# A change to a kernel

A Trainium2 kernel in raw Bass. Each change is traced through the code before it is run; then its result is given, and at the end why.

## The inputs

From the reference program:

~~~python
D_MODEL = 1024
BATCH = 1
SEQ = 512
DEPTH = 1
ROPE_THETA = 500000.0
EPS = 1e-6
Q_BLOCK = 128
NEG = -1e30
MLA_HEADS = 8
MLA_NOPE = 64
MLA_ROPE = 32
MLA_QK = MLA_NOPE + MLA_ROPE
MLA_V = 64
MLA_Q_LORA = 768
MLA_KV_LORA = 256
NSA_HEADS = 8
NSA_KV_GROUPS = 2
NSA_REP = NSA_HEADS // NSA_KV_GROUPS
NSA_HEAD = 64
NSA_ROT = NSA_HEAD // 4
CMP_LEN = 32
CMP_STRIDE = 16
CMP_HIDDEN = 256
SEL_LEN = 64
SEL_TOP = 8
SEL_Q_BLOCK = 64
WINDOW = 256
N_NSA_BRANCH = 3
FORCE_BONUS = 1e4
KV_W = NSA_KV_GROUPS * NSA_HEAD
N_BRANCH = 2
D_FF = -(-8 * D_MODEL // (3 * 256)) * 256
N_MOD = 6
IN_SIZES = (MLA_Q_LORA, MLA_KV_LORA, MLA_ROPE, NSA_HEADS * NSA_HEAD,
            KV_W, KV_W, KV_W, KV_W, KV_W, KV_W,
            NSA_HEADS * N_NSA_BRANCH, D_MODEL, D_MODEL)
D_IN = sum(IN_SIZES)
DEPTH_2 = 2
HEAD_DIM = 64
N_HEADS = D_MODEL // HEAD_DIM
N_HEADS_A = N_HEADS // 4
N_HEADS_B = N_HEADS // 4
N_HEADS_C = N_HEADS - N_HEADS_A - N_HEADS_B
WIDTH_A = N_HEADS_A * HEAD_DIM
def setup_inputs(seed=0):
    out = dict(first_inputs(seed))
    for name, value in second_inputs(seed + 1).items():
        if name != "x":
            out[name + "_2"] = value
    return out
def setup_inputs(seed=0):
    import zlib
    import numpy as np
    out = dict(_drawn_inputs(seed))
    spreads = {}
    factors = {'norm1_gain': 8.0,
     'mla_q_a_gain': 8.0,
     'mla_kv_a_gain': 8.0,
     'mla_q_gain': 8.0,
     'mla_k_gain': 8.0,
     'nsa_q_gain': 8.0,
     'nsa_kc_gain': 8.0,
     'nsa_ks_gain': 8.0,
     'nsa_kw_gain': 8.0,
     'cmp_pos_k': 8.0,
     'cmp_w1_k': 3.048,
     'cmp_w2_k': 3.172,
     'cmp_pos_v': 4.097,
     'norm2_gain': 7.092,
     'g_mix_2': 2.992,
     'lambda_k1_2': 4.108,
     'lambda_q2_2': 2.84,
     'g_diff_2': 42.848,
     'g_ffn_2': 7.945,
     'conv_b_2': 15.498,
     'g_final_2': 22.924}
    for name, (base, spread) in spreads.items():
        noise = np.random.default_rng([zlib.crc32(name.encode()), seed]).standard_normal(out[name].shape)
        drawn = base * np.exp(spread * noise) if base else spread * noise
        out[name] = __import__('jax').numpy.asarray(drawn.astype(out[name].dtype))
    for name, factor in factors.items():
        out[name] = (out[name] * factor).astype(out[name].dtype)
    return out
~~~

## The kernel

This version passes the check below. Parts that the changes do not touch are left out, as marked.

~~~python
import math
from contextlib import ExitStack
import numpy as np
import concourse.bass as bass
from concourse import mybir
D_MODEL, SEQ = 1024, 512
P = 128
KD = D_MODEL // P
TT = SEQ // P
LAYERS = 2
MLA_HEADS, MLA_NOPE, MLA_ROPE, MLA_V = 8, 64, 32, 64
MLA_QK = MLA_NOPE + MLA_ROPE
Q_LORA, KV_LORA = 768, 256
HEADS, GROUPS, HD = 8, 2, 64
REP = HEADS // GROUPS
# ... lines 16 to 38 left out
HALVED = N_UP - 4
OPERAND = {"M1": "A11", "M5": "S1", "M4": "A22", "M6": "S2", "M2": "A12", "M3": "S4", "M7": "S3"}
RING = 8
class Products:
    def __init__(self, n_slabs):
        self.order = []
        for n in range(n_slabs + 1):
            if n < n_slabs:
                self.order += [("M1", n), ("M5", n)]
            if n > 0:
                self.order.append(("M4", n - 1))
            if n < n_slabs - 1:
                self.order += [("M6", n), ("M2", n), ("M3", n), ("M7", n)]
            if n == n_slabs - 1:
                self.order += [("M6", n), ("M3", n), ("M7", n), ("M2", n)]
        self.at = {p: j for j, p in enumerate(self.order)}
        total = len(self.order)
        self.slot = [j % RING for j in range(total - 4)] + [4, 5, 6, 7]
        self.before, held = [], {}
# ... lines 58 to 60 left out
        self.after = {before: j for j, before in enumerate(self.before) if before is not None}
        self.free = [max(held[0], held[1]), max(held[2], held[3])]
        self.done, self.pool_low, self.dve_low = [], [], []
        done = pool = vec = 0
        for what, _ in self.order:
            done += what != "M4"
            vec += OPERAND[what] in ("S1", "S4")
            pool += OPERAND[what] in ("A11", "S2", "A12", "S3")
            self.done.append(done)
            self.pool_low.append(pool)
            self.dve_low.append(vec)
PRODUCTS = Products(HALVED)
# ... lines 73 to 95 left out
def build(nc, xT_d, slabs_d, ada_d, c_d, cols_d, rows_d, consts_d, strips_d, pos_d, cpos_d,
# ... lines 97 to 101 left out
    with ctx:
# ... lines 103 to 127 left out
        def at(name, offset, shape, dt=f32):
# ... lines 129 to 213 left out
        w_sums = [s_low[:, 0], s_low[:, 1]] + [aux[:, 1, 512 * i:512 * i + 512].rearrange("p (k f) -> p k f", k=4)
# ... lines 215 to 232 left out
        PS = ctx.enter_context(nc.psum_tensor("PS", [P, 8, 512], f32))
# ... lines 234 to 266 left out
        hi_done, slab_split, slab_used = sem("hi_done"), sem("slab_split"), sem("slab_used")
        zero_ready = sem("zero_ready")
        ada_loaded = [sem("ada_loaded0"), sem("ada_loaded1")]
        ada_used = sem("ada_used")
        arrived = {"pe": sem("pe_arrived"), "act": sem("act_arrived"), "dve": sem("dve_arrived")}
        x_ready, sq_ready, mean_ready, root_ready = sem("x_ready"), sem("sq_ready"), sem("mean_ready"), sem("root_ready")
        pair_ready = sem("pair_ready")
        part_ready, part_hi, part_low = sem("part_ready"), sem("part_hi"), sem("part_low")
        banks_drained, bank_done, bank_free = sem("banks_drained"), sem("bank_done"), sem("bank_free")
        act_low_ready, rotated, lam_summed = sem("act_low_ready"), sem("rotated"), sem("lam_summed")
        diff_sq, diff_sum, diff_root, diff_ready = sem("diff_sq"), sem("diff_sum"), sem("diff_root"), sem("diff_ready")
        up_drained, up_first = sem("up_drained"), sem("up_first")
        silu_ready, prod_ready, act_hi_ready = sem("silu_ready"), sem("prod_ready"), sem("act_hi_ready")
        gain_hi, gain_low = sem("gain_hi"), sem("gain_low")
        tok_sum, tok_root, tok_inv = sem("tok_sum"), sem("tok_root"), sem("tok_inv")
        conv_started, conv_ready = sem("conv_started"), sem("conv_ready")
        heads_sq, heads_sum, heads_root = sem("heads_sq"), sem("heads_sum"), sem("heads_root")
        latents_sq, latents_sum, latents_root = sem("latents_sq"), sem("latents_sum"), sem("latents_root")
        angles_ready, trig_ready = sem("angles_ready"), sem("trig_ready")
        stage_ready = sem("stage_ready")
        cmp_turned, cmp_act, cmp_dve, flat_ready = sem("cmp_turned"), sem("cmp_act"), sem("cmp_dve"), sem("flat_ready")
        cmp_hidden, hidden_ready = sem("cmp_hidden"), sem("hidden_ready")
        hidden_turned, hid_copied = sem("hidden_turned"), sem("hid_copied")
        cmp_out, cmp_taken, ck_root, ck_ready = sem("cmp_out"), sem("cmp_taken"), sem("ck_root"), sem("ck_ready")
        q_ready, ks_ready, kw_ready, sig_ready = sem("q_ready"), sem("ks_ready"), sem("kw_ready"), sem("sig_ready")
        nsa_turned, nsa_act, nsa_dve = sem("nsa_turned"), sem("nsa_act"), sem("nsa_dve")
        ck_turned, ckk_ready = sem("ck_turned"), sem("ckk_ready")
        c_scored, c_masked, c_shifted, c_probs = sem("c_scored"), sem("c_masked"), sem("c_shifted"), sem("c_probs")
        c_turned, c_copied_act, c_copied_dve = sem("c_turned"), sem("c_copied_act"), sem("c_copied_dve")
        c_valued, c_taken_act, c_taken_dve = sem("c_valued"), sem("c_taken_act"), sem("c_taken_dve")
        c_summed, latents_ready = sem("c_summed"), sem("latents_ready")
        latents_inv = sem("latents_inv")
        q_taken_act, q_taken_dve = sem("q_taken_act"), sem("q_taken_dve")
        kv_done, kv_taken = sem("kv_done"), sem("kv_taken")
        mla_sq, mla_sum, mla_root, mla_inv = sem("mla_sq"), sem("mla_sum"), sem("mla_root"), sem("mla_inv")
        mla_q_ready, mla_k_ready = sem("mla_q_ready"), sem("mla_k_ready")
        mla_turned, mla_act, mla_dve = sem("mla_turned"), sem("mla_act"), sem("mla_dve")
        attended, combined = sem("attended"), sem("combined")
        lam_ready = sem("lam_ready")
        early_hi, early_low, up_scaled = sem("early_hi"), sem("early_low"), sem("up_scaled")
        last_taken_act, last_taken_dve = sem("last_taken_act"), sem("last_taken_dve")
        turned = sem("turned")
        turned_act, turned_dve = sem("turned_act"), sem("turned_dve")
        scores_ready, scores_masked, probs_ready = sem("scores_ready"), sem("scores_masked"), sem("probs_ready")
        probsT_ready, copied_act, copied_dve = sem("probsT_ready"), sem("copied_act"), sem("copied_dve")
        pv_done, out_used = sem("pv_done"), sem("out_used")
        x_shifted = sem("x_shifted")
        plain_first, plain_silu, plain_done = sem("plain_first"), sem("plain_silu"), sem("plain_done")
        w_summed, op_hi, op_pool_low, op_dve_low = sem("w_summed"), sem("op_hi"), sem("op_pool_low"), sem("op_dve_low")
        op_used, snapped = sem("op_used"), sem("snapped")
        c11_taken, c12_taken, c21_taken, c22_taken = (sem("c11_taken"), sem("c12_taken"), sem("c21_taken"),
                                                      sem("c22_taken"))
        gates_silu, pair_done, b_hi_ready, b_low_ready = (sem("gates_silu"), sem("pair_done"), sem("b_hi_ready"),
                                                          sem("b_low_ready"))
        stored = sem("stored")
        UP0 = N_IN + N_TAIL + N_QB + N_KVB + N_GATE + N_OM + N_ON + N_WOUT
        HALVED0 = UP0 + N_UP - HALVED
        F_HALVED = N_UP - HALVED
# ... lines 325 to 335 stand in the diff
            return raw[:, (HALVED0 + n) % 2, :].rearrange("p (k f) -> p k f", k=KD)
        def halves_of(n):
            return g_all[:, n // 2 % 2] if n % 2 == 0 else a_all[:, F_HALVED + n - 1:F_HALVED + n + 1, :]
        block = ctx.enter_context(nc.Block())
        @block.sync
        def _(sp):
            def load_first_ada(k):
                for u in (0, 1):
                    sp.dma_start(first_row(k, u), ada_d[KD * u + k]).then_inc(ada_first_loaded[k], 16)
            def load_slab(slot, n):
                src = slabs_d[n] if isinstance(n, int) else slabs_d[ds(n, 1)].rearrange("o p f -> (o p) f")
                sp.dma_start(raw[:, slot, :], src).then_inc(slab_loaded[slot], 16)
            def load_ada(slot, n, home):
                sp.dma_start(home[:, slot, :], ada_d[n]).then_inc(ada_loaded[slot], 16)
            def row_column(name):
                a = ROWS[name][0]
                return rows_d[a:a + MLA_NOPE].rearrange("(p o) -> p o", o=1)
            sp.dma_start(crow[:], c_d.partition_broadcast(P)).then_inc(crow_loaded, 16)
            sp.dma_start(xT[:], xT_d).then_inc(x_loaded, 16)
            for dst, src in ((consts[:], consts_d), (cols[:], cols_d)):
                sp.dma_start(dst, src).then_inc(const_loaded, 16)
            for k in (0, 1, 2):
                load_first_ada(k)
            load_slab(0, 2)
            for k in (3, 4):
                load_first_ada(k)
            load_slab(1, 3)
            for k in (5, 6, 7):
                load_first_ada(k)
            for dst, src in ((rows[:], rows_d.partition_broadcast(P)), (strip2[:], strips_d[0]),
                             (posi[:, 0:2 * TT], pos_d), (posi[0:N_CMP, TT * 2:TT * 2 + 1], cpos_d),
                             (posi[N_CMP:N_PAIR, TT * 2:TT * 2 + 1], cpos_d),
                             (q_cols[0:MLA_NOPE, 0:1], row_column("mla_q")),
                             (q_cols[0:MLA_NOPE, 1:2], row_column("mla_k")),
                             (cmpp[:], cmpp_d), (cmpw2[:], cmpw2_d)):
                sp.dma_start(dst, src).then_inc(rest_loaded, 16)
            def two_slabs(i):
                for s in (0, 1):
                    sp.wait_ge(slab_split, 2 * i + (s - 1))
                    load_slab(s, 2 * i + s)
            def some_ada(o, part, home, first=None, ks=range(KD)):
                for k in ks:
                    if o + k >= 2:
                        sp.wait_ge(ada_used, o + k - 1)
                    if first and k < 2:
                        sp.wait_ge(*first)
                    load_ada(k % 2, KD * part + k, home)
            for s in (0, 1):
                sp.wait_ge(slab_split, s + 1)
                load_slab(s, s)
            gates0 = (N_IN + N_TAIL + N_QB + N_KVB) // 2
            with sp.Fori(2, gates0) as i:
                two_slabs(i)
            two_slabs(gates0)
            two_slabs(gates0 + 1)
            some_ada(0, 3, ada_late, first=(mla_q_ready, 1))
            some_ada(KD, 2, aux, first=(attended, 1), ks=range(4))
            gates2 = 2 * gates0 + 4
# ... lines 394 to 415 left out
        def _(pool):
# ... lines 417 to 422 left out
            def split(slot, n, nth, first=False, piece=SLAB, size=SLAB):
# ... lines 424 to 431 left out
                for c in cuts:
                    low = nc.gpsimd.tensor_tensor(w_lo[:, slot, c], raw[:, slot, c], w_hi[:, slot, c].bitcast(f32),
                                                  ALU.subtract)
                low.then_inc(slab_split, 1)
            def halved_low():
                for j, (what, n) in enumerate(PRODUCTS.order):
                    name = OPERAND[what]
                    if name in ("S1", "S4"):
                        continue
                    if name == "A22":
                        pool.wait_ge(w_summed, 4 * n + 4)
                    pool.wait_ge(op_hi, j + 1)
                    nc.gpsimd.tensor_tensor(ring_slot(w_lo, j), operand(j), ring_slot(w_hi, j).bitcast(f32), ALU.subtract
                                            ).then_inc(slab_split if name == "A22" else op_pool_low, 1)
                own.skipped += HALVED + 1
            def split_first(n):
                pool.wait_ge(slab_loaded[n], 16)
                cuts = [slice(a, a + PIECE) for a in range(0, SLAB, PIECE)]
                def low(j):
                    pool.wait_ge(piece_hi, 4 * n + j + 1)
                    nc.gpsimd.tensor_tensor(w_lo[:, n, cuts[j]], raw[:, n, cuts[j]], w_hi[:, n, cuts[j]].bitcast(f32),
                                            ALU.subtract).then_inc(piece_split, 1)
# ... lines 454 to 466 left out
            def rotate(x, tmp, n):
# ... lines 468 to 478 left out
                nc.gpsimd.tensor_tensor(x1, a, b, ALU.subtract)
# ... lines 480 to 528 left out
            for n in [mlp0] + [mlp0 + N_UP + N_DOWN + layer * PER_LAYER + first for layer in range(LAYERS)
# ... lines 530 to 534 left out
                if n == mlp0:
                    for k in (n + 2, n + 3):
                        pool.wait_ge(hi_done, k + 1)
                        nc.gpsimd.tensor_tensor(w_lo[:, k % 2, :], raw[:, k % 2, :], w_hi[:, k % 2, :].bitcast(f32),
                                                ALU.subtract).then_inc(slab_split, 1)
                    halved_low()
                    at = HALVED0 + HALVED
                    pool.wait_ge(op_hi, len(PRODUCTS.order) + 2)
                    for u in (0, 1):
                        cut = slice(512 * u, 512 * u + 512)
                        if u:
                            pool.wait_ge(op_dve_low, PRODUCTS.dve_low[-1] + 1)
                        low = nc.gpsimd.tensor_tensor(w_lo[:, 0, cut], raw[:, 0, cut], w_hi[:, 0, cut].bitcast(f32),
                                                      ALU.subtract)
# ... lines 549 to 726 left out
        def _(pe):
# ... lines 728 to 874 left out
                    for s in (1, 2):
                        one((par + s) % 2, 2 * i + (base + s), 4 * i + 2 * s, False, False)
                for s in (N_DOWN - 2, N_DOWN - 1):
                    if s == N_DOWN - 1:
                        pe.wait_ge(act_low_ready, at_.ffn)
                    one((par + s) % 2, base + s, 2 * s, False, s == N_DOWN - 1)
                at_.slab += N_DOWN
            def project_halves(t):
                base, par = at_.slab, at_.slab % 2
                def bank_ready(b):
                    if b > 3:
                        pe.wait_ge(c11_taken, HALVED)
                    elif b > 1:
                        pe.wait_ge(c12_taken, HALVED if b == 2 + (HALVED - 1) % 2 else HALVED - 1)
                    else:
                        pe.wait_ge(c21_taken, HALVED if b == (HALVED - 1) % 2 else HALVED - 1)
                for s in range(N_DOWN):
                    pe.wait_ge(slab_split, base + s + 1)
                    if s == 0:
                        pe.wait_ge(b_low_ready, 2)
                    slab_features((par + s) % 2, 2, 1024, lambda k: b_hi[:, 2 * s + k, :], lambda k: b_lo[:, 2 * s + k, :],
                                  lambda b: b, s == 0, s == N_DOWN - 1,
                                  ready=(lambda k: pe.wait_ge(b_low_ready, 2 * s + k + 1)) if s else None,
                                  bank_ready=bank_ready if s == 0 else None,
                                  order=(4, 6, 7, 0, 2, 3, 5, 1) if s == 0 else range(KD) if s == N_DOWN - 1 else None,
                                  banks_signal=s == N_DOWN - 1)
                at_.slab += N_DOWN
            def up_halves():
                ready = part_waits()
                for half in (0, 1):
                    for u in (0, 1):
                        n = at_.slab + 2 * half + u
                        feature_slab_fill(n % 2, 2 * half + u, n, f_hi, f_lo, ready if half == u == 0 else None,
                                          plain_first)
                f4 = {"11": (0, 0), "12": (0, 256), "21": (4, 0), "22": (4, 256)}
                def moving(what, k):
                    if what in ("M1", "M2", "M3"):
                        k0, q0 = f4[{"M1": "11", "M2": "21", "M3": "22"}[what]]
                        return (f_hi[:, k0 + k, q0:q0 + 256], f_lo[:, k0 + k, q0:q0 + 256])
                    i = {"M5": 0, "M6": 1, "M7": 2, "M4": 3}[what]
                    return xs_hi[i][:, k, :], xs_lo[i][:, k, :]
                for j, (what, n) in enumerate(PRODUCTS.order):
                    if what == "M4":
                        pe.wait_ge(slab_split, HALVED0 + n + 1)
                        pe.wait_ge(c22_taken, n + 1)
                    elif what in ("M5", "M3"):
                        pe.wait_ge(op_dve_low, PRODUCTS.dve_low[j])
                    else:
                        pe.wait_ge(op_pool_low, PRODUCTS.pool_low[j])
                    if n == 0 and what in ("M5", "M6", "M7", "M4"):
                        pe.wait_ge(part_low, at_.part + {"M5": 1, "M6": 3, "M7": 2, "M4": 4}[what])
                    if what == "M1":
                        if n < 2:
                            pe.wait_ge(plain_done, n + 1)
                        if n >= 2:
                            pe.wait_ge(c21_taken, n - 1)
                    if what == "M5":
                        if n < 2:
                            pe.wait_ge(plain_done, n + 1)
# ... lines 934 to 946 stand in the diff
                        first = what in ("M1", "M5", "M2") and k == 0
                        nc.tensor.matmul(out, wh[:, k, :], xh, start=first, stop=False, skip_group_check=True)
                        nc.tensor.matmul(out, wh[:, k, :], xl, start=False, stop=False, skip_group_check=True)
                        last = nc.tensor.matmul(out, wl[:, k, :], xh, start=False, stop=k == 3, skip_group_check=True)
                    last.then_inc(slab_used if what == "M4" else op_used, 1)
                at_.part += 4
                at_.slab += N_UP
            def feature_slab_fill(slot, quarter, n, hi, lo, ready=None, first_signal=None, bank_ready=None):
                pe.wait_ge(slab_split, n + 1)
                slab_features(slot, 8, 256, lambda k: hi[:, k, :], lambda k: lo[:, k, :],
                              lambda b: 2 * quarter + b, True, True, ready=ready, bank_ready=bank_ready,
                              order=(0, 1) if first_signal and not ready else None, first_signal=first_signal)
            def gates():
                ready, par = part_waits(), at_.slab % 2
                for q in range(4):
                    if q >= 2:
                        pe.wait_ge(turned_dve, at_.turn_d - (2 if q == 2 else 0))
                    feature_slab_fill((par + q) % 2, q, at_.slab + q, g_hi, g_lo, ready if q == 0 else None)
                for q in range(4):
                    pe.wait_ge(banks_drained, at_.drain + q + 1)
                    feature_slab_fill((par + q) % 2, q, at_.slab + 4 + q, g_hi, g_lo)
                at_.slab += N_GATE
                at_.drain += N_GATE
            def early_pair(base, layer):
                def bank_free_of(b):
                    if b == 0:
                        pe.wait_ge(pair_ready, at_.pairs + 1)
                    else:
                        pe.wait_ge(x_ready, at_.x + 2)
                feature_slab_fill(base % 2, 0, base, u_hi, u_lo,
                                  lambda k: pe.wait_ge(early_low, KD * layer + k + 1), up_first, bank_free_of)
                squares_mean(t3, 4)
                at_.x += KD
                feature_slab_fill((base + 1) % 2, 1, base + 1, u_hi, u_lo, None, up_first)
            def ffn_up(early=None):
                base, par, drained = at_.slab, at_.slab % 2, at_.ffn
                ready = part_waits()
                def pair(i, half, guarded):
                    for u in (0, 1):
                        if guarded:
                            pe.wait_ge(act_low_ready, 4 * i + (drained + 2 * half - 2))
                        feature_slab_fill((par + u) % 2, 2 * half + u, 4 * i + (base + 2 * half + u), f_hi, f_lo,
                                          ready if not guarded and half == u == 0 else None, up_first)
                if early is None:
                    pair(0, 0, False)
                    pair(0, 1, False)
                else:
                    early_pair(base, early)
                    for u in (0, 1):
                        feature_slab_fill((par + u) % 2, 2 + u, base + 2 + u, f_hi, f_lo, ready if u == 0 else None,
                                          up_first)
                with pe.Fori(1, FB // 4) as i:
                    pair(i, 0, True)
                    pair(i, 1, True)
                pair(FB // 4, 0, True)
                at_.slab += N_UP
                at_.ffn += FB
            def turn(items, split=False, bank0=0, ready=None):
                counts = None if split else turned_counts(items)
# ... lines 1006 to 1370 left out
        def _(act):
# ... lines 1372 to 1622 left out
            at_.slab = N_IN + N_TAIL
            at_.slab += N_QB + N_KVB
            high_parts(t2, g_hi, mod[:, 0:KD])
            turn_split_high(om_splits, bank0=4)
            for q in range(N_GATE):
                act.wait_ge(slab_used, at_.slab + q + 1)
                A(gate[:, 2 * q:2 * q + 2, :], PS[:, 2 * (q % 4):2 * (q % 4) + 2, :],
                  ACT.Sigmoid).then_inc(banks_drained, 1)
            turn_split_high(on_splits)
            for k in range(KD):
                act.wait_ge(part_ready, at_.part + k + 1)
                A(m_hi[:, k, :], PS[:, k, :] if k < 2 else mrg[:, k, :], ACT.Copy).then_inc(part_hi, 1)
            at_.part += KD
            at_.slab += N_GATE + N_OM + N_ON + N_WOUT
            def early_parts(t, gain):
                A(small[:, 8:9], eps_c, ACT.Sqrt)
                for k in range(KD):
                    act.wait_ge(x_ready, at_.x + k + 1)
                    A(PS[:, k, :] if k in (0, 2, 4) else t[:, k, :], xT[:, k, :], ACT.Square).then_inc(sq_ready, 1)
                    A(u_hi[:, k, :], xT[:, k, :], ACT.Copy, scale=gain[:, k:k + 1]).then_inc(early_hi, 1)
                at_.x += KD
                at_.norms += 1
                act.wait_ge(mean_ready, at_.norms)
                at_.roots += 1
                A(t[:, KD, :], PS[:, 4, :], ACT.Sqrt, bias=eps_c).then_inc(root_ready, 1)
                high_parts(t, f_hi)
            def mlp_halves():
                shift = mod[:, 3 * KD:4 * KD]
                norm(t3, f_hi, shift)
                for k in range(KD):
                    act.wait_ge(part_low, at_.part - KD + k + 1)
                    A(t3[:, k, :], t3[:, k, :], ACT.Identity, bias=shift[:, k:k + 1]).then_inc(x_shifted, 1)
                def whole_high(n):
                    act.wait_ge(slab_loaded[n % 2], 16 * (n // 2) + 16)
                    act.wait_ge(slab_split, n)
                    act.wait_ge(slab_used, n - 1)
                    A(w_hi[:, n % 2, :], raw[:, n % 2, :], ACT.Copy).then_inc(hi_done, 1)
                whole_high(HALVED0 - 2)
                for n, i in enumerate((0, 2, 1, 3)):
                    act.wait_ge(part_ready, at_.part + n + 1)
                    A(xs_hi[i][:], x_sums[i][:], ACT.Copy).then_inc(part_hi, 1)
                at_.part += 4
                def plain(f):
                    half, b = divmod(f, 2)
                    if b == 0:
                        act.wait_ge(plain_first, 2 * half + 1)
                    else:
                        act.wait_ge(slab_used, at_.slab + 2 * half + 1)
                    if f > 0:
                        act.wait_ge(plain_done, f)
                    A(g_one[:], PS[:, 4 * half + b, :], ACT.Silu).then_inc(plain_silu, 1)
                def high(j):
                    what, n = PRODUCTS.order[j]
                    name = OPERAND[what]
                    before = PRODUCTS.before[j]
                    if before is None:
                        act.wait_ge(slab_used, HALVED0 - 1 + j // 4)
                    elif PRODUCTS.order[before][0] == "M4":
                        act.wait_ge(slab_used, HALVED0 + PRODUCTS.order[before][1] + 1)
# ... lines 1682 to 1688 stand in the diff
                def b_high(f):
                    if f < F_HALVED:
                        act.wait_ge(plain_done, f + 1)
                    else:
                        act.wait_ge(pair_done, HALVED // 2 if f > 15 else (f - F_HALVED) // 2 + 1)
                    A(b_hi[:, f, :], a_all[:, f, :], ACT.Copy).then_inc(b_hi_ready, 1)
                plain(0)
                whole_high(HALVED0 - 1)
                plain(1)
                for j in range(4):
                    high(j)
                plain(2)
                plain(3)
                for j in range(4, RING - 1):
                    high(j)
                for p, (what, n) in enumerate(PRODUCTS.order):
                    to = halves_of(n)
                    if what == "M4":
                        act.wait_ge(slab_used, HALVED0 + n + 1)
                        A(to[:, 1, 0:256], PS[:, n % 2, 0:256], ACT.Copy).then_inc(c21_taken, 1)
                        if n % 2 == 0:
                            act.drain()
                            act.wait_ge(c12_taken, n + 1)
                            act.wait_ge(c22_taken, n + 1)
                            A(to, to, ACT.Silu).then_inc(gates_silu, 1)
                    if what == "M1":
                        if n % 2 == 0 and n >= 4:
                            act.wait_ge(pair_done, n // 2 - 1)
                        act.wait_ge(op_used, PRODUCTS.done[p])
                        A(to[:, 0, 0:256], PS[:, n % 2, 0:256], ACT.Copy).then_inc(snapped, 1)
                    if what == "M5":
                        act.wait_ge(op_used, PRODUCTS.done[p])
                        A(to[:, 1, 256:512], PS[:, 2 + n % 2, 0:256], ACT.Copy).then_inc(snapped, 1)
                    if what == "M6":
                        act.wait_ge(op_used, PRODUCTS.done[p])
                        A(to[:, 0, 256:512], PS[:, n % 2, 0:256], ACT.Copy).then_inc(snapped, 1)
                    if p == 0:
                        high(RING - 1)
                    if p in PRODUCTS.after:
                        high(PRODUCTS.after[p])
                    if what == "M5" and n == HALVED - 1:
                        b_high(0)
                        b_high(1)
                    if p == PRODUCTS.free[0]:
                        act.wait_ge(slab_loaded[0], 16 * ((HALVED0 + HALVED) // 2) + 16)
                        act.wait_ge(slab_used, HALVED0 + HALVED - 1)
                        for u in (1, 0):
                            act.wait_ge(op_used, PRODUCTS.done[PRODUCTS.free[u]])
                            A(w_hi[:, 0, 1024 * u:1024 * u + 1024], raw[:, 0, 1024 * u:1024 * u + 1024], ACT.Copy
                              ).then_inc(op_hi, 1)
                for f in range(2, FB):
                    b_high(f)
                at_.slab += N_UP + N_DOWN
            def mlp(layer):
                early_parts(t3, col("ffn", layer * KD, KD))
                fill0, f0 = at_.slab, at_.ffn
                def filled(i, half, b, slabs):
                    if b == 0:
                        act.wait_ge(up_first, 4 * i + (f0 + 2 * half + slabs))
# ... lines 1748 to 1827 left out
        def _(dve):
# ... lines 1829 to 1831 left out
            def then(_ins):
                dve.drain()
            def low_part(k, t, hi, lo, shift=None):
                dve.wait_ge(part_hi, at_.part + k + 1)
                if shift is None:
                    V.tensor_tensor(lo[:, k, :], t[:, k, :], hi[:, k, :].bitcast(f32), ALU.subtract
                                    ).then_inc(part_low, 1)
                else:
                    V.scalar_tensor_tensor(out=lo[:, k, :], in0=t[:, k, :], scalar=shift[:, k:k + 1],
                                           in1=hi[:, k, :].bitcast(f32), op0=ALU.add, op1=ALU.subtract
# ... lines 1842 to 1866 left out
            def residual(n, t, factor=None, gained=None, early=None, layer=None):
                at_.slab += n
                low0 = KD * at_.mixes
                def gained_low(k):
                    dve.wait_ge(gain_hi, low0 + k + 1)
                    V.scalar_tensor_tensor(out=f_lo[:, k, :], in0=xT[:, k, :], scalar=gained[:, k:k + 1],
                                           in1=f_hi[:, k, :].bitcast(f32), op0=ALU.mult, op1=ALU.subtract
                                           ).then_inc(gain_low, 1)
                def early_part(k):
                    dve.wait_ge(early_hi, KD * layer + k + 1)
                    V.scalar_tensor_tensor(out=u_lo[:, k, :], in0=xT[:, k, :], scalar=early[:, k:k + 1],
                                           in1=u_hi[:, k, :].bitcast(f32), op0=ALU.mult, op1=ALU.subtract
# ... lines 1879 to 1918 left out
            def turn_split_low(items, bank0=0):
                for n, (_, hi, lo, gain) in enumerate(items):
                    dve.wait_ge(turned_act, at_.turn_a + n + 1)
                    V.scalar_tensor_tensor(out=lo, in0=PS[:, (bank0 + n) % 8, :], scalar=1.0 if gain is None else gain,
                                           in1=hi.bitcast(f32), op0=ALU.mult, op1=ALU.subtract
# ... lines 1924 to 1929 left out
            def reduce_angles(ang, k, cosv, sinv):
                magic = 1.5 * 2.0 ** 23
                then(V.tensor_scalar(k, ang, 1.0 / (2 * math.pi), magic, ALU.mult, ALU.add))
                then(V.tensor_scalar(k, k, magic, None, ALU.subtract))
# ... lines 1934 to 1939 left out
            def rotate(x1, x2, cosv, sinv, tmp, n):
# ... lines 1941 to 1948 left out
                V.tensor_tensor(x1, a, b, ALU.subtract)
# ... lines 1950 to 2053 left out
            def first_low(k):
                dve.wait_ge(part_hi, k + 1)
                V.scalar_tensor_tensor(out=h_lo[:, k, :], in0=PS[:, 5, :], scalar=sh1[:, k:k + 1],
                                       in1=h_hi[:, k, :].bitcast(f32), op0=ALU.add, op1=ALU.subtract
# ... lines 2058 to 2175 left out
            V.tensor_tensor(mv, mv, mn3.unsqueeze(3).to_broadcast([P, REP * TT, GROUPS, N_CMP]), ALU.subtract
# ... lines 2177 to 2182 left out
            s4 = sums.rearrange("p (r t g) -> p r t g", r=REP, t=TT)
            then(V.tensor_tensor(s4, s4, const("rowvalid").unsqueeze(1).unsqueeze(3)
# ... lines 2185 to 2246 left out
            attend(nsa_jobs + mla_jobs, (ring_n,), s_banks=3, also=mla_also)
            meet()
            dve.wait_ge(inv_kept, 1)
            scaled(t2, g_hi, g_lo, inv_rms[:], sc1, sh1)
            turn_split_low(om_splits, bank0=4)
            modulate_more(KD, 2, aux, crow[:])
            modulate_more(2 * KD, 4, aux, crow[:])
            turn_split_low(on_splits)
            V.tensor_copy(aux[:, 0, :], crow[:])
            then(V.tensor_tensor(mod[:, 2 * KD:5 * KD], mod[:, 2 * KD:5 * KD], col("ada_b", 2 * KD, 3 * KD), ALU.add))
            then(V.scalar_tensor_tensor(out=sc2, in0=sc2, scalar=1.0, in1=col("norm2", 0, KD), op0=ALU.add,
                                        op1=ALU.mult))
            at_.slab = N_IN + N_TAIL + N_QB + N_KVB + N_GATE + N_OM
            def gate_mla(k):
                V.tensor_tensor(mrg[:, k, :], PS[:, k, :], gate[:, k, :], ALU.mult).then_inc(bank_free, 1)
            def merged_low(k, total):
                dve.wait_ge(part_hi, at_.part + k + 1)
                V.tensor_tensor(m_lo[:, k, :], total, m_hi[:, k, :].bitcast(f32), ALU.subtract).then_inc(part_low, 1)
            def gate_nsa(k):
                o = PS[:, k, :]
                V.tensor_tensor(o, o, gate[:, KD + k, :], ALU.mult)
                dve.drain()
                V.tensor_tensor(o if k < 2 else mrg[:, k, :], o, mrg[:, k, :], ALU.add).then_inc(part_ready, 1)
                if k == 1:
                    for j in (0, 1):
                        merged_low(j, PS[:, j, :])
                        dve.drain().then_inc(bank_free, 1)
                if k > 1:
                    dve.drain().then_inc(bank_free, 1)
            dve.wait_ge(banks_drained, N_IN // 2 + 1 + N_GATE)
            banks(gate_mla)
            at_.slab += N_ON
            banks(gate_nsa)
            for k in range(2, KD):
                merged_low(k, mrg[:, k, :])
            at_.part += KD
            residual(N_WOUT, t3, gt1)
            def mlp_halves():
                norm(t3, f_hi, f_lo, sc2, sh2)
                dve.wait_ge(x_shifted, KD)
                b11, b12, b21, b22 = (t3[:, k:k + 4, q:q + 256] for k in (0, 4) for q in (0, 256))
                x1, x2, x3, x4 = x_sums
                V.tensor_tensor(x1[:], b12, b11, ALU.subtract).then_inc(part_ready, 1)
                then(V.tensor_tensor(x3[:], b22, b12, ALU.subtract).then_inc(part_ready, 1))
                then(V.tensor_tensor(x2[:], b22, x1[:], ALU.subtract).then_inc(part_ready, 1))
                V.tensor_tensor(x4[:], b21, x2[:], ALU.subtract).then_inc(part_ready, 1)
                for n, i in enumerate((0, 2, 1, 3)):
                    dve.wait_ge(part_hi, at_.part + n + 1)
                    V.tensor_tensor(xs_lo[i][:], x_sums[i][:], xs_hi[i][:].bitcast(f32), ALU.subtract
                                    ).then_inc(part_low, 1)
                at_.part += 4
                def plain(f):
                    half, b = divmod(f, 2)
                    if b == 0:
                        dve.wait_ge(plain_first, 2 * half + 2)
                    else:
                        dve.wait_ge(slab_used, at_.slab + 2 * half + 2)
                    dve.wait_ge(plain_silu, f + 1)
                    V.tensor_tensor(a_all[:, f, :], g_one[:], PS[:, 4 * half + 2 + b, :], ALU.mult).then_inc(plain_done, 1)
# ... lines 2306 to 2320 stand in the diff
                    V.tensor_tensor(ring_slot(w_lo, j), operand(j), ring_slot(w_hi, j).bitcast(f32), ALU.subtract
                                    ).then_inc(op_dve_low, 1)
                def used(what, n):
                    dve.wait_ge(op_used, PRODUCTS.done[PRODUCTS.at[what, n]])
                def take_22(n):
                    used("M7", n)
                    to = halves_of(n)[:, 1, 256:512]
                    V.tensor_tensor(to, PS[:, n % 2, 0:256], to, ALU.add).then_inc(c22_taken, 1)
# ... lines 2329 to 2335 stand in the diff
                    to = halves_of(n)[:, 0, 256:512]
                    V.tensor_tensor(to, PS[:, 2 + n % 2, 0:256], to, ALU.add).then_inc(c12_taken, 1)
                def multiply(i):
                    dve.wait_ge(gates_silu, i + 1)
                    dve.wait_ge(c21_taken, 2 * i + 2)
                    dve.drain()
                    to = halves_of(2 * i + 1)
                    V.tensor_tensor(to, halves_of(2 * i), to, ALU.mult).then_inc(pair_done, 1)
                def b_low(f):
                    dve.wait_ge(b_hi_ready, f + 1)
                    V.tensor_tensor(b_lo[:, f, :], a_all[:, f, :], b_hi[:, f, :].bitcast(f32), ALU.subtract
                                    ).then_inc(b_low_ready, 1)
                plain(0)
                plain(1)
                sums(0)
                low("M5", 0)
                plain(2)
                plain(3)
                low("M3", 0)
                for n in range(HALVED):
                    if n > 0:
                        take_22(n - 1)
                    if n + 1 < HALVED:
                        sums(n + 1)
                        low("M5", n + 1)
                    if n > 0 and n % 2 == 0:
                        multiply(n // 2 - 1)
                    if n + 1 < HALVED:
                        take_11(n)
                        low("M3", n + 1)
                        take_12(n)
                b_low(0)
                b_low(1)
                take_12(HALVED - 1)
                take_22(HALVED - 1)
                dve.wait_ge(op_hi, len(PRODUCTS.order) + 1)
                V.tensor_tensor(w_lo[:, 0, 1024:2048], raw[:, 0, 1024:2048], w_hi[:, 0, 1024:2048].bitcast(f32),
                                ALU.subtract).then_inc(op_dve_low, 1)
                take_11(HALVED - 1)
                for f in range(2, 8):
                    b_low(f)
                multiply(HALVED // 2 - 1)
                for f in range(8, FB):
                    b_low(f)
                at_.slab += N_UP
                modulate_more(3 * KD, 5, ada_last, aux[:, 0, :])
                then(V.tensor_tensor(gt2, gt2, col("ada_b", 5 * KD, KD), ALU.add))
                residual(N_DOWN, t4, gt2, col("mix", 0, KD))
            def mlp(layer):
                norm(t3, f_hi, f_lo, col("ffn", layer * KD, KD))
                f0 = at_.ffn
                def one(i, half, b):
                    f = 4 * i + (2 * half + b)
                    n = 4 * i + (f0 + 2 * half + b + 1)
                    g = PS[:, 4 * half + b, :]
                    dve.drain()
                    dve.wait_ge(conv_started, 4 * i + (at_.conv + 2 * half + b + 1))
                    for tap in (1, 0):
                        for t, bank, fb in ((tg, 4 * half + b, 0), (tv, 4 * half + 2 + b, FB)):
# ... lines 2395 to 2406 left out
                    V.tensor_tensor(a_lo[:, ds(f, 1), :], g.unsqueeze(1), a_hi[:, ds(f, 1), :].bitcast(f32), ALU.subtract
# ... lines 2408 to 2432 left out
            for layer in range(LAYERS):
# ... lines 2434 to 2465 left out
                then(V.tensor_tensor(lam_c, small[:, 5:6], small[:, 4:5], ALU.subtract))
                then(V.tensor_scalar(lam_c, lam_c, LAM_INIT[layer], None, ALU.subtract))
# ... lines 2468 to 2473 left out
                def o2_low(n, i):
                    dve.wait_ge(turned_act, at_.turn_a + n + 1)
                    V.tensor_tensor(o2_splits[i][2], PS[:, 3, :], o2_splits[i][1].bitcast(f32), ALU.subtract
# ... lines 2477 to 2588 left out
~~~

## The check

Each version is built for the chip and then run in the instruction-level simulator with its race detector on. The run must end, and the outputs must be finite and agree with the reference within bounds. A version can fail by a data race, a semaphore race, a deadlock, NaN or inf, wrong values, a read of memory that it has not written, or a refusal by the build. The simulator fills memory that was never written with NaN and refuses most reads of bytes that still belong to an earlier tile.

## Change 1, to the kernel above

~~~diff
--- before.py
+++ after.py
@@ -325,11 +325,15 @@
         def ring_slot(t, j):
             slot = PRODUCTS.slot[j]
             return t[:, slot // 4, 512 * (slot % 4):512 * (slot % 4) + 512].rearrange("p (k f) -> p k f", k=4)
+        def sum_of(i, n):
+            if i in (2, 3) or n == 0:
+                return w_sums[i - 1]
+            return PS[:, 6 if i == 1 else 7, :].rearrange("p (k f) -> p k f", k=4)
         def operand(j):
             what, n = PRODUCTS.order[j]
             name = OPERAND[what]
             if name[0] == "S":
-                return w_sums[int(name[1]) - 1]
+                return sum_of(int(name[1]), n)
             r, c = int(name[1]) - 1, int(name[2]) - 1
             return slab_blocks(n)[:, 4 * c:4 * c + 4, 128 * r:128 * r + 128]
         def slab_blocks(n):
@@ -934,13 +938,13 @@
                         if n >= 2:
                             pe.wait_ge(c12_taken, n - 1)
                     if what == "M2":
-                        if n < 4:
-                            pe.wait_ge(plain_done, 3 + n % 2)
-                        if n >= 4:
-                            pe.wait_ge(c11_taken, n - 3)
+                        if n < 2:
+                            pe.wait_ge(plain_done, 3 + n)
+                        if n >= 2:
+                            pe.wait_ge(c11_taken, n - 1)
                     if what in ("M6", "M3", "M7"):
                         pe.wait_ge(snapped, 3 * n + {"M6": 1, "M3": 2, "M7": 3}[what])
-                    out = PS[:, 4 + n % 4 if what == "M2" else 2 + n % 2 if what in ("M5", "M3") else n % 2, 0:256]
+                    out = PS[:, 4 + n % 2 if what == "M2" else 2 + n % 2 if what in ("M5", "M3") else n % 2, 0:256]
                     wh, wl = ring_slot(w_hi, j), ring_slot(w_lo, j)
                     for k in range(4):
                         xh, xl = moving(what, k)
@@ -1682,7 +1686,7 @@
                     else:
                         act.wait_ge(op_used, PRODUCTS.done[before])
                     if name[0] == "S":
-                        act.wait_ge(w_summed, 4 * n + {"S1": 1, "S3": 2, "S2": 3, "S4": 4}[name])
+                        act.wait_ge(w_summed, 4 * n + {"S1": 2, "S2": 2, "S4": 3, "S3": 4}[name])
                     else:
                         act.wait_ge(slab_loaded[(HALVED0 + n) % 2], 16 * ((HALVED0 + n) // 2) + 16)
                     A(ring_slot(w_hi, j), operand(j), ACT.Copy).then_inc(op_hi, 1)
@@ -2306,15 +2310,17 @@
                 def sums(n):
                     w = slab_blocks(n)
                     a11, a12, a21, a22 = (w[:, k:k + 4, f:f + 128] for f in (0, 128) for k in (0, 4))
-                    s1, s2, s3, s4 = w_sums
+                    s1, s2, s3, s4 = (sum_of(i, n) for i in (1, 2, 3, 4))
                     dve.wait_ge(slab_loaded[(HALVED0 + n) % 2], 16 * ((HALVED0 + n) // 2) + 16)
                     dve.drain()
-                    V.tensor_tensor(s1, a21, a22, ALU.add).then_inc(w_summed, 1)
+                    then(V.tensor_tensor(s1, a21, a22, ALU.add).then_inc(w_summed, 1))
+                    if n > 0:
+                        dve.wait_ge(op_pool_low, PRODUCTS.pool_low[PRODUCTS.at["M6", n - 1]])
+                    then(V.tensor_tensor(s2, s1, a11, ALU.subtract).then_inc(w_summed, 1))
+                    V.tensor_tensor(s4, a12, s2, ALU.subtract).then_inc(w_summed, 1)
                     if n > 0:
                         dve.wait_ge(op_pool_low, PRODUCTS.pool_low[PRODUCTS.at["M7", n - 1]])
-                    then(V.tensor_tensor(s3, a11, a21, ALU.subtract).then_inc(w_summed, 1))
-                    then(V.tensor_tensor(s2, s1, a11, ALU.subtract).then_inc(w_summed, 1))
-                    V.tensor_tensor(s4, a12, s2, ALU.subtract).then_inc(w_summed, 1)
+                    V.tensor_tensor(s3, a11, a21, ALU.subtract).then_inc(w_summed, 1)
                 def low(what, n):
                     j = PRODUCTS.at[what, n]
                     dve.wait_ge(op_hi, j + 1)
@@ -2329,7 +2335,7 @@
                 def take_11(n):
                     used("M2", n)
                     to = halves_of(n)[:, 0, 0:256]
-                    V.tensor_tensor(to, PS[:, 4 + n % 4, 0:256], to, ALU.add).then_inc(c11_taken, 1)
+                    V.tensor_tensor(to, PS[:, 4 + n % 2, 0:256], to, ALU.add).then_inc(c11_taken, 1)
                 def take_12(n):
                     used("M3", n)
                     dve.wait_ge(snapped, 3 * n + 3)
~~~

### Trace

1. The hunks in order.
- Hunk 1: new `sum_of(i, n)`. S2, S3 and all sums of n = 0 stay in `w_sums` (SBUF). For n ≥ 1, S1 moves to `PS[:, 6, :]` and S4 to `PS[:, 7, :]`. `operand(j)` calls it.
- Hunk 2: TensorE's M2 output goes from bank `4 + n % 4` to `4 + n % 2`; its waits become `plain_done` 3 + n for n < 2 and `c11_taken` n − 1 otherwise.
- Hunk 3: ScalarE's `w_summed` thresholds become S1: 2, S2: 2, S4: 3, S3: 4.
- Hunk 4: VectorE's `sums(n)` writes in the order s1, s2, s4, s3, with a new `op_pool_low` wait on M6 of n − 1 and a drain after s1.
- Hunk 5: `take_11` reads bank `4 + n % 2`.

2. Product order, by hand: j = 0 M1,0; 1 M5,0; 2 M6,0; 3 M2,0; 4 M3,0; 5 M7,0; 6 M1,1; 7 M5,1; 8 M4,0; 9 M6,1; 10 M2,1; 11 M3,1; 12 M7,1; 13 M1,2; 14 M5,2; 15 M4,1.

3. Legality. The view is 128 × 4 × 128 four-byte values, 2 KiB, exactly one bank. The Trainium skill, PSUM — Partial Sum Buffer, states that GpSimd has no PSUM access, that a VectorE instruction takes at most one PSUM tensor input, and that two engines on one bank × quadrant at once collide, reads included. GpSimd's `halved_low` has `if name in ("S1", "S4"): continue`, so its `operand(j)` is only S2, S3 or a raw block. `s2 = s1 − a11` has one PSUM input; `s4 = a12 − s2` and `s1 = a21 + a22` have none; `low` has one, `operand(j)`. Writes into PSUM come from `raw` blocks and are four-byte if `raw` is f32, which its subtraction against `.bitcast(f32)` indicates. Every operand is legal.

4. Is the first write of bank 6 ordered after its earlier users? `feature_slab_fill` with quarter 3 writes banks 6 and 7; VectorE's `plain(2)` reads `PS[:, 6]` and `plain(3)` reads `PS[:, 7]`, the latter after `slab_used` ≥ slab + 4, the last plain fill. `sums(1)` comes after both on VectorE and begins with `dve.drain()`. ScalarE's `plain` reads only banks 0, 1, 4, 5. M2 no longer writes 6 or 7. The drain closes it for both banks.

5. Bank 6, ScalarE against VectorE within slab n. VectorE writes s1 (count 4n + 1) and reads it for s2 (4n + 2). ScalarE's `high` for M5,n waits for 4n + 2, so both VectorE accesses are complete. Then `low("M5", n)` reads bank 6 after `op_hi` ≥ j + 1. For n = 1: threshold 6, j = 7, `op_hi` ≥ 8. The accesses are serial.

6. Bank 6 across slabs. `sums(n + 1)` overwrites s1 after `low("M5", n)`, which waited for ScalarE's copy, and after `dve.drain()`. The removed wait is not needed here; s1 had none before it in the old order either, and the drain is the closing line.

7. Bank 7. `sums(n + 1)` writes s4 (4(n + 1) + 3). The earlier readers are ScalarE's `high` of M3,n and `low("M3", n)`, issued in trip n − 1 of the loop (or before the loop for n = 0, in SBUF). `low` waits for `op_hi`, and the drain at the head of `sums(n + 1)` completes it. ScalarE's new read waits for 4(n + 1) + 3; the following s3 instruction touches SBUF only. `low("M3", n + 1)` reads after `op_hi`. No overlap on bank 7.

8. s2 and s3 in SBUF. s2 of slab n − 1 is read by ScalarE (M6) and by GpSimd, which waits `op_hi` ≥ j + 1 first; the new wait on `pool_low[M6, n − 1]` (n = 1: j = 2, value 2) covers both. VectorE's own read of s2 in the previous s4 is drained. s3 waits on `pool_low[M7, n − 1]` (n = 1: A11, S2, A12, S3 gives 4). The s2 write is drained before s4 reads it. s4 and s3 share no written bytes, so the missing drain between them is harmless.

9. Can `w_summed` be met by the wrong increment? All four come from VectorE. The same page states that the VectorE queue is strict FIFO and that an increment attached to an engine instruction fires on its completion. Counts 1 and 2 are each followed by a drain. Count 3 (s4) and count 4 (s3) have no drain between them; both are equal-sized instructions on one in-order queue, and count 3 belongs to s4 in issue order. Thresholds match: S2 2, S4 3, S3 4. GpSimd's A22 wait for 4n + 4 still covers the last reader of `raw`: s3 reads a11 and a21, s4 read a12 before it.

10. Banks 4 and 5. M2,0 waits `plain_done` 3 (f = 2 done, which followed ScalarE's Silu read of bank 4); M2,1 waits 4 (bank 5). M2,2 waits `c11_taken` ≥ 1, which is `take_11(0)` on bank 4; M2,n waits for `take_11(n − 2)`, same parity. `take_11(n)` waits `used("M2", n)`. M2's `start=True` clears only its own bank.

11. Deadlock? M2,n needs `take_11(n − 2)`, in trip n − 2, after `take_22(n − 3)`, `sums(n − 1)`, `low("M5", n − 1)`, possibly `multiply`. `sums(n − 1)` needs GpSimd's M7,n − 2 low, `low` needs the high of M5,n − 1; `multiply` needs `c21_taken` from M4,n − 3. All concern products earlier than M2,n, whose highs wait on products about eight earlier. For n = 2: `take_11(0)` needs `sums(1)` (j = 5 low), high 7, and M2,0. ScalarE issues highs 0 to 6, then high 7 at p = 0. High 4 needs count 3, high 5 count 4, both from `sums(0)`, which has no new wait. High 7 now needs count 6, behind `op_pool_low` ≥ 2, which needs only high 2. The new M6 wait is weaker than the M7 wait that previously stood before s2. No cycle forms.

12. The following phase. `project_halves` writes all banks; `bank_ready(b)` for b > 3 waits `c11_taken` ≥ HALVED. On VectorE `take_11(HALVED − 1)` follows `low("M5", HALVED − 1)` and `low("M3", HALVED − 1)`, the last readers of banks 6 and 7, each behind ScalarE's read. Is their completion covered? TensorE also waits `b_low_ready` ≥ 2, from `b_low(1)`, issued after them on the same in-order queue; and M5 and M3 of the last slab, earlier on TensorE, waited `op_dve_low` for exactly those instructions. That wait closes it directly. With s = 0 the first flag is true, so leftover sums are overwritten; the body of `slab_features` is left out. The last slab's order, M2 after M7, leaves banks 4 and 5 covered by `c11_taken`.

13. Values. s1 = a21 + a22, s2 = s1 − a11, s4 = a12 − s2, s3 = a11 − a21, as before. `sum_of(i, n)` names the same bytes for writer and readers: for n = 0, `w_sums[0]` and `w_sums[3]` are written by `sums(0)` before counts 2 and 3.

14. Weighing. No fault follows from the printed lines. The riskiest new access is ScalarE's read of bank 6 beside VectorE's read for s2, closed by the threshold `"S1": 2`; next is TensorE's reuse of banks 6 and 7, closed by the `op_dve_low` waits of M5 and M3. The version is expected to pass.

Verdict before the run: it passes the check (chance of passing: 82 in 100).

### Result

The version passed the check. It also gave the right result on a Trainium2 chip.

## Why change 1 passed

A near version failed with a data race:

~~~text
PsumBankConflict: PSUM bank conflict (core 0): DVE READ(PS) and the earlier Activation READ(PS) both use PSUM bank 6, partitions 0-31, and nothing orders them: the earlier instruction is Activation instruction #379 and engine DVE is only synchronized with Activation instructions through #376.
Prior Instruction I-12543 : ACT Activation wait:S[w_summed]>=5 out=[dt.float32r@w_hi_set+3584:[[4096, 128], [1, 512]]] in=[dt.float32@PS_set+3072:[[4096, 128], [1, 512]], 0, 1, 0] func=ActivationFunctionType.Copy  update:S[op_hi]++1
[cut]
~~~

From that version to this one:

~~~diff
--- before.py
+++ after.py
@@ -1687,5 +1687,5 @@
                         act.wait_ge(op_used, PRODUCTS.done[before])
                     if name[0] == "S":
-                        act.wait_ge(w_summed, 4 * n + {"S1": 1, "S3": 2, "S2": 3, "S4": 4}[name])
+                        act.wait_ge(w_summed, 4 * n + {"S1": 2, "S2": 2, "S4": 3, "S3": 4}[name])
                     else:
                         act.wait_ge(slab_loaded[(HALVED0 + n) % 2], 16 * ((HALVED0 + n) // 2) + 16)
@@ -2314,10 +2314,12 @@
                     dve.wait_ge(slab_loaded[(HALVED0 + n) % 2], 16 * ((HALVED0 + n) // 2) + 16)
                     dve.drain()
-                    V.tensor_tensor(s1, a21, a22, ALU.add).then_inc(w_summed, 1)
+                    then(V.tensor_tensor(s1, a21, a22, ALU.add).then_inc(w_summed, 1))
+                    if n > 0:
+                        dve.wait_ge(op_pool_low, PRODUCTS.pool_low[PRODUCTS.at["M6", n - 1]])
+                    then(V.tensor_tensor(s2, s1, a11, ALU.subtract).then_inc(w_summed, 1))
+                    V.tensor_tensor(s4, a12, s2, ALU.subtract).then_inc(w_summed, 1)
                     if n > 0:
                         dve.wait_ge(op_pool_low, PRODUCTS.pool_low[PRODUCTS.at["M7", n - 1]])
-                    then(V.tensor_tensor(s3, a11, a21, ALU.subtract).then_inc(w_summed, 1))
-                    then(V.tensor_tensor(s2, s1, a11, ALU.subtract).then_inc(w_summed, 1))
-                    V.tensor_tensor(s4, a12, s2, ALU.subtract).then_inc(w_summed, 1)
+                    V.tensor_tensor(s3, a11, a21, ALU.subtract).then_inc(w_summed, 1)
                 def low(what, n):
                     j = PRODUCTS.at[what, n]
~~~

The riskiest place is PSUM bank 6, where `sum_of` puts S1 for n ≥ 1. Two engines read it: ScalarE's `high` copy, and VectorE's `V.tensor_tensor(s2, s1, a11, ALU.subtract)`. The deciding rule is in the Trainium skill, PSUM — Partial Sum Buffer: two engines on one bank × quadrant at once collide, even when both only read. The message agrees.

The near version kept `"S1": 1`. For n = 1 that is 4 + 1 = 5, the printed `w_summed>=5`. The offset 3072 is 6 × 512, bank 6, and 3584 is ring slot 7, product M5,1. Count 5 covers the write of s1 alone. The VectorE read is cut from the message. It is likely the s2 subtraction, since `low("M5", 1)` waits for `op_hi` ≥ 8. In the kernel before the change the same two reads were unordered, but s1 lay in SBUF in `w_sums`, outside the bank rule.

Two edits keep this version right. The s2 subtraction now follows s1 and gives count 4n + 2, and ScalarE waits with `"S1": 2`, which is 6 for n = 1. The copy thus starts after VectorE's read. The threshold alone, with s2 still third in `sums`, would likely leave the pair unordered (not run).

The trace in hindsight. Step 5 decided it: threshold 6 for n = 1 puts ScalarE's read of bank 6 after the s2 subtraction, at the place where the near version conflicted.

Step 11 says `op_pool_low` ≥ 2 "needs only high 2". It needs `op_hi` ≥ 3, highs 0 to 2, and GpSimd's earlier `hi_done` waits before `halved_low`. The conclusion stands. Step 6 speaks of a "removed wait", but the diff removes none in `sums`: it moves s3 and its M7 wait behind s4 and adds the M6 wait. Step 3 says that the writes into PSUM come from `raw` blocks, but s4 also reads s2 from `w_sums`, and the written dtype is that of `PS`, declared f32 in the printed code.

Step 11's "about eight earlier" rested on the left-out lines that fill `before`, step 12's overwrite on the left-out `slab_features`, and step 3's f32 `raw` on an inference. The pass shows that none caused a fault. Step 9 took counts 3 and 4 from queue order; the race detector raised nothing there.

To carry over. When a buffer moves from SBUF into a PSUM bank, list every engine that touches the bank and check that read-against-read pairs are ordered too. A wait that covers only the write is not enough if the writer's engine reads the bank again afterwards and nothing orders that read against the other engine's.
